# A change to a kernel

A Trainium2 kernel in Tile for eight cores. Each change is traced through the code before it is run; then its result is given, and at the end why.

## The inputs

From the reference program:

~~~python
D_MODEL = 1024
BATCH = 1
SEQ = 1024
DEPTH = 1
MIX_WIDTH = D_MODEL
ATT_WIDTH = MIX_WIDTH // 2
GMLP_WIDTH = MIX_WIDTH - ATT_WIDTH
ATT_HEAD_DIM = 64
N_ATT_HEADS = ATT_WIDTH // ATT_HEAD_DIM
N_GMLP_GROUPS = 8
GMLP_GROUP_DIM = GMLP_WIDTH // N_GMLP_GROUPS
CHUNK = 128
Q_BLOCK = 128
D_FF = 2816
CONV_WIDTH = 3
EPS = 1e-6
Q_END = ATT_WIDTH
K_END = 2 * ATT_WIDTH
V_END = 3 * ATT_WIDTH
U_END = V_END + GMLP_WIDTH
G_END = U_END + GMLP_WIDTH
IN_COLS = G_END + N_ATT_HEADS
kernel_name = "fox_gmlp_convffn_hybrid"
_drawn_inputs = setup_float32
def setup_float32(seed: int = 0) -> dict:
    key = jax.random.key(0)
    ks = jax.random.split(key, 16)
    f32 = jnp.float32
    x = jax.random.normal(ks[0], (BATCH, SEQ, D_MODEL), f32)
    norm_mix_g = 1.0 + 0.02 * jax.random.normal(ks[1], (DEPTH, D_MODEL), f32)
    w_in = jax.random.normal(ks[2], (DEPTH, D_MODEL, IN_COLS), f32) * D_MODEL ** -0.5
    b_forget = 2.0 + 0.5 * jax.random.normal(ks[3], (DEPTH, N_ATT_HEADS), f32)
    gmlp_norm_g = 1.0 + 0.02 * jax.random.normal(ks[4], (DEPTH, GMLP_WIDTH), f32)
    w_spatial = jax.random.normal(ks[5], (DEPTH, N_GMLP_GROUPS, CHUNK, CHUNK), f32) * CHUNK ** -0.5
    b_spatial = 1.0 + 0.1 * jax.random.normal(ks[6], (DEPTH, N_GMLP_GROUPS, CHUNK), f32)
    w_out = jax.random.normal(ks[7], (DEPTH, MIX_WIDTH, D_MODEL), f32) * MIX_WIDTH ** -0.5
    norm_ffn_g = 1.0 + 0.02 * jax.random.normal(ks[8], (DEPTH, D_MODEL), f32)
    w_up = jax.random.normal(ks[9], (DEPTH, D_MODEL, 2 * D_FF), f32) * D_MODEL ** -0.5
    conv_w = jax.random.normal(ks[10], (DEPTH, CONV_WIDTH, 2 * D_FF), f32) * CONV_WIDTH ** -0.5
    conv_b = 0.01 * jax.random.normal(ks[11], (DEPTH, 2 * D_FF), f32)
    w_down = jax.random.normal(ks[12], (DEPTH, D_FF, D_MODEL), f32) * D_FF ** -0.5
    norm_final_g = 1.0 + 0.02 * jax.random.normal(ks[13], (D_MODEL,), f32)
    return {"x": x, "norm_mix_g": norm_mix_g, "w_in": w_in, "b_forget": b_forget,
            "gmlp_norm_g": gmlp_norm_g, "w_spatial": w_spatial, "b_spatial": b_spatial,
            "w_out": w_out, "norm_ffn_g": norm_ffn_g, "w_up": w_up, "conv_w": conv_w,
            "conv_b": conv_b, "w_down": w_down, "norm_final_g": norm_final_g}
def setup_float32(seed=0):
    import zlib
    import numpy as np
    out = dict(_drawn_inputs(seed))
    spreads = {}
    factors = {'norm_mix_g': 3.543,
     'gmlp_norm_g': 8.0,
     'norm_ffn_g': 4.552,
     'conv_b': 22.153,
     'norm_final_g': 7.537}
    for name, (base, spread) in spreads.items():
        noise = np.random.default_rng([zlib.crc32(name.encode()), seed]).standard_normal(out[name].shape)
        drawn = base * np.exp(spread * noise) if base else spread * noise
        out[name] = __import__('jax').numpy.asarray(drawn.astype(out[name].dtype))
    for name, factor in factors.items():
        out[name] = (out[name] * factor).astype(out[name].dtype)
    return out
def setup_inputs():
    return {k: jnp.asarray(v).astype(jnp.bfloat16) for k, v in setup_float32(0).items()}
~~~

## The kernel

This version passes the check below. Parts that the changes do not touch are left out, as marked.

~~~python
import concourse.bass as bass
from concourse import mybir
from concourse.libnrt import PhysicalAddress
from concourse.replica_groups import get_dma_mask_from_physical, logical_to_physical_core_id
from concourse.kernels.custom_comms.mesh import tile_mesh_allgather_device, tile_mesh_alltoall_device
AF = mybir.ActivationFunctionType
ALU = mybir.AluOpType
AX = mybir.AxisListType
BF = mybir.dt.bfloat16
F32 = mybir.dt.float32
G8 = [list(range(8))]
EPS = 1e-6
# ... lines 13 to 21 left out
def kernel(tc, ins, outs):
# ... lines 23 to 30 left out
    with tc.sbuf_pool(name="sb", bufs=1) as sb, tc.sbuf_pool(name="wk", bufs=2) as wk, tc.psum_pool(
        name="pp", bufs=8
    ) as pp, tc.manual_schedule(engines={E.PE, E.Activation, E.DVE, E.SP}):
        TAGS = {"ps": 4, "nat": 3, "po": 1}
        def ps(dt=F32, shape=(128, 512), tag="ps"):
            return pp.tile(list(shape), dt, tag=tag, name=tag, bufs=TAGS[tag])
        identf = sb.tile([128, 128], F32, name="identf")
        ident = sb.tile([128, 128], BF, name="ident")
        triu = sb.tile([128, 128], F32, name="triu")
        onesf = sb.tile([128, 128], F32, name="onesf")
        onesb = sb.tile([1, 128], BF, name="onesb")
        maskq = sb.tile([128, 128], BF, name="maskq")
        pairs = sb.tile([128, 128], F32, name="pairs")
        quads = sb.tile([128, 128], F32, name="quads")
        epst = sb.tile([128, 1], F32, name="epst")
        zb = sb.tile([128, 512], BF, name="zb")
        w_in_sb = sb.tile([128, 8, 321], BF, name="w_in_sb", tag="early0")
        w_out_sb = sb.tile([128, 8, 1024], BF, name="w_out_sb")
# ... lines 49 to 54 stand in the diff
        cw = sb.tile([4, 704], BF, name="cw")
        wsp = sb.tile([128, 128], BF, name="wsp")
        gate = sb.tile([1, 8], BF, name="gate")
        nc.scalar.preload_act_table_set("natural_log_exp_and_others")
        nc.sync.dma_start(out=xt[:, 0, :], in_=x[0:128, :])
        nc.sync.dma_start(out=xt[:, 1, :], in_=x[128:256, :])
        nc.sync.dma_start(out=rows[0:8, :], in_=ins["norm_mix_g"][0].rearrange("(t p) -> t p", p=128))
        nc.sync.dma_start(out=xt[:, 2, :], in_=x[256:384, :])
        nc.sync.dma_start(out=rows[8:16, :], in_=ins["norm_ffn_g"][0].rearrange("(t p) -> t p", p=128))
        nc.sync.dma_start(out=rows[16:17, :], in_=ins["b_spatial"][0])
        nc.sync.dma_start(out=xt[:, 3, :], in_=x[384:512, :])
        pid = nc.sync.partition_id()
        nc.vector.memset(zb[:], 0.0)
        nc.vector.memset(identf[:], 0.0)
        nc.vector.memset(onesf[:], 1.0)
        nc.vector.memset(onesb[:], 1.0)
        nc.vector.memset(epst[:], EPS)
        nc.gpsimd.affine_select(out=identf[:], in_=identf[:], compare_op=ALU.not_equal, fill=1.0, base=0,
                                pattern=[[-1, 128]], channel_multiplier=1)
        nc.vector.tensor_copy(ident[:], identf[:])
        nc.gpsimd.affine_select(out=maskq[:], in_=zb[:, 0:128], compare_op=ALU.is_ge, fill=NEG, base=0,
                                pattern=[[-1, 128]], channel_multiplier=1)
        nc.gpsimd.affine_select(out=triu[:], in_=onesf[:], compare_op=ALU.is_ge, fill=0.0, base=0,
                                pattern=[[1, 128]], channel_multiplier=-1)
        for m, n in ((pairs, 64), (quads, 32)):
# ... lines 80 to 89 stand in the diff
            for dst, src in ((128, 1536), (192, 2048), (256, 1024), (0, 0), (64, 512)):
                nc.sync.dma_start(out=w_in_sb[:, :, dst:dst + 64], in_=w_in_v[:, :, bass.ds(pid * 64 + src, 64)])
        nc.gpsimd.dma_start(out=prow[:, 0:64], in_=ins["gmlp_norm_g"][:, :])
        nc.gpsimd.dma_start(out=prow[:, 64:65], in_=ins["b_forget"][:, :])
        nc.gpsimd.dma_start(out=wsp[:], in_=ins["w_spatial"][0, 0])
        nc.gpsimd.dma_start(out=prow[:, 65:65 + 1024], in_=ins["norm_final_g"][:].unsqueeze(0))
        def load_cw():
            for a in range(2):
                nc.sync.dma_start(out=cw[0:3, a * 352:(a + 1) * 352],
                                  in_=ins["conv_w"][0][:, bass.ds(pid * 352 + a * 2816, 352)])
                nc.sync.dma_start(out=cw[3:4, a * 352:(a + 1) * 352],
                                  in_=ins["conv_b"][0:1, bass.ds(pid * 352 + a * 2816, 352)])
        def load_w_out(r0, r1):
            for r in range(r0, r1, 4):
                for a in range(2):
                    w_o = w_out[a * 512 + r * 64:a * 512 + r * 64 + 256, :].rearrange("(r p) n -> p r n", p=64)
                    nc.sync.dma_start(out=w_out_sb[a * 64:(a + 1) * 64, r:r + 4], in_=w_o)
        def load_w_up(k0, k1):
            w_up_v = w_up.rearrange("(t p) c -> p t c", p=128)
            for a in (1, 0):
                nc.sync.dma_start(out=w_up_sb[:, k0:k1, a * 352:(a + 1) * 352],
                                  in_=w_up_v[:, k0:k1, bass.ds(pid * 352 + a * 2816, 352)])
        def load_w_dn(r0, r1):
            for r in range(r0, r1):
                if r >= 6:
                    w_dn_sb[r] = sb.tile([128, 3, 1024], BF, name=f"wd{r}", tag=f"early{r - 6}")
                nc.sync.dma_start(out=w_dn_sb[r][:, 0:2, :],
                                  in_=w_down[r * 352:r * 352 + 256, :].rearrange("(t p) n -> p t n", p=128))
                nc.sync.dma_start(out=w_dn_sb[r][0:96, 2, :], in_=w_down[r * 352 + 256:r * 352 + 352, :])
        def hold(i, ap):
            nc.sync.dma_start(out=gate[:, i:i + 1], in_=ap)
        par = sb.tile([128, 17], F32, name="par")
        bc65 = sb.tile([128, 65], F32, name="bc65")
        wsT = sb.tile([128, 128], BF, name="wsT")
        def params0():
            p0 = ps()
            nc.tensor.matmul(p0[:, 0:17], lhsT=rows[:], rhs=ident[0:17, 0:17], start=True, stop=True)
            nc.vector.tensor_copy(par[:], p0[:, 0:17])
# ... lines 128 to 134 stand in the diff
        qa = sb.tile([66, 1024], BF, name="qa")
        ka = sb.tile([66, 1024], BF, name="ka")
        vaug = sb.tile([128, 8, 65], BF, name="vaug")
        uv = sb.tile([128, 8, 128], BF, name="uv")
        z = sb.tile([128, 8], F32, name="z")
        nlf = sb.tile([128, 8], F32, name="nlf")
# ... lines 141 to 144 left out
        mixr = [sb.tile([128, 8, 64], BF, name=f"mixr{h}") for h in range(2)]
        h2 = [sb.tile([128, 512], F32, name=f"h2_{h}") for h in range(2)]
        hs0 = sb.tile([128, 512], BF, name="hs0")
        hs = [sb.tile([128, 512], BF, name=f"hsend{h}") for h in range(2)]
        xT = [sb.tile([128, 8, 512], BF, name=f"xT{h}", tag=f"xT{h}") for h in range(2)]
        rsr = [sb.tile([128, 8, 64], F32, name=f"rsr{h}") for h in range(2)]
        hr = [sb.tile([128, 8, 512], BF, name=f"hrecv{h}") for h in range(2)]
# ... lines 152 to 162 stand in the diff
            nc.gpsimd.memset(vaug[:, :, 64:65], 1.0)
# ... lines 164 to 182 stand in the diff
            nts[key] = wk.tile([128, 512], BF, name="hn", tag="hn")
            nc.vector.tensor_scalar(nts[key][:], src, s3[:], None, ALU.mult)
        def nt_tr(key):
            tp = ps(BF, (128, 4, 2, 64), "nat")
            for d in range(4):
                nc.tensor.transpose(tp[:, d], nts[key][:, d * 128:(d + 1) * 128], ident[:])
            nts[key] = tp
        def nt_ev(key, gain, dst):
            nc.vector.tensor_tensor(dst.rearrange("p (c d f) -> p d c f", c=2, d=4), nts[key][:],
                                    gain.rearrange("p (c d) -> p d c", c=2).unsqueeze(3).to_broadcast(
                                        [128, 4, 2, 64]), ALU.mult)
        def gather(dst, src):
            tile_mesh_allgather_device(tc, dst, src, "R p f -> S p R f", replica_groups=G8)
        xs = {}
        def x_sq(t):
# ... lines 198 to 205 stand in the diff
            nc.vector.tensor_scalar(hn[:], xt[:, t, :], xs[t][:], None, ALU.mult)
            xs[t] = hn
        def x_tr(t):
            tp = ps(BF, (128, 8, 128))
            for k in range(8):
                nc.tensor.transpose(tp[:, k], xs[t][:, k * 128:(k + 1) * 128], ident[:])
            xs[t] = tp
        def x_ev(t):
            nc.vector.tensor_tensor(xT[0][:, :, t * 128:(t + 1) * 128], xs[t][:],
                                    par[:, 0:8].unsqueeze(2).to_broadcast([128, 8, 128]), ALU.mult)
        def stage0_send(h):
            nt_ev("x", par[:, 0:8], hs0[:])
            tile_mesh_allgather_device(tc, xT[h][:].rearrange("p k (r f) -> p k r f", r=8),
                                       hs0[:].rearrange("p (k f) -> p k f", k=8), "R p k f -> S p k R f",
                                       replica_groups=G8)
        def warm(n, src, tag="ps"):
            p = ps(tag=tag)
            for i in range(n):
                nc.tensor.matmul(p[:], lhsT=zb[:, 0:128], rhs=src, start=(i == 0), stop=(i == n - 1))
        pns = {}
        def nat(h, t, k0=0, k1=8):
            if t % 2 == 0 and k0 == 0:
                pns[h, t // 2] = ps(F32, (128, 2, 193), "nat")
            pn = pns[h, t // 2]
            for kt in range(k0, k1):
                nc.tensor.matmul(pn[:, t % 2, :], lhsT=xT[h][:, kt, t * 128:(t + 1) * 128],
                                 rhs=w_in_sb[:, kt, 128:321], start=(kt == 0), stop=(kt == 7))
        def zadd(h, tt):
            T = 4 * h + 2 * tt
            nc.vector.tensor_scalar(z[:, T:T + 2], pns[h, tt][:, :, 192], bc65[:, 64:65], None, ALU.add)
        def vcopy(h):
            for tt in range(2):
                T = 4 * h + 2 * tt
                nc.vector.tensor_copy(vaug[:, T:T + 2, 0:64], pns[h, tt][:, :, 128:192])
        def gelu(h, tt):
            T = 4 * h + 2 * tt
            nc.scalar.activation(uv[:, T:T + 2, :], pns[h, tt][:, :, 0:128], AF.Gelu_apprx_tanh)
        def qk(h, k0, k1):
            if k0 == 0:
                pns[h, "q"] = ps()
            for kt in range(k0, k1):
                nc.tensor.matmul(pns[h, "q"][:], lhsT=w_in_sb[:, kt, 0:128], rhs=xT[h][:, kt, :],
                                 start=(kt == 0), stop=(kt == 7))
        def qk_out(h, i):
            cols = slice(h * 512, h * 512 + 512)
            pq = pns[h, "q"]
            if i == 0:
                nc.scalar.mul(qa[0:64, cols], pq[0:64, :], 0.125)
            else:
                nc.scalar.copy(ka[0:64, cols], pq[64:128, :])
        def forget1(h):
            t4 = slice(4 * h, 4 * h + 4)
            ab = wk.tile([128, 4], F32, name="ab", tag="ab")
            ex = wk.tile([128, 4], F32, name="ex", tag="ex")
            ln = wk.tile([128, 4], F32, name="ln", tag="ln")
            mn = wk.tile([128, 4], F32, name="mn", tag="mn")
            nc.vector.tensor_scalar(mn[:], z[:, t4], 0.0, None, ALU.min)
            nc.vector.scalar_tensor_tensor(ab[:], mn[:], 2.0, z[:, t4], ALU.mult, ALU.subtract)
            nc.scalar.activation(ex[:], ab[:], AF.Exp)
            nc.scalar.activation(ln[:], ex[:], AF.Ln, bias=1.0)
            pns[h, "f"] = (ln, mn)
        def forget2(h):
            t4 = slice(4 * h, 4 * h + 4)
            ln, mn = pns[h, "f"]
            nc.vector.tensor_tensor(nlf[:, t4], ln[:], mn[:], ALU.subtract)
            nc.vector.tensor_tensor_scan(pref[:, 4 * h + 1:4 * h + 5], onesf[:, 0:4], nlf[:, t4],
                                         pref[:, 4 * h:4 * h + 1], ALU.mult, ALU.add)
        def forget3(h):
            t4 = slice(4 * h, 4 * h + 4)
            pc = ps()
# ... lines 276 to 279 left out
        def crow_mm(h):
            pr = ps()
            for t in range(4):
                nc.tensor.matmul(pr[64:66, t * 128:(t + 1) * 128], lhsT=chl[:, 4 * h + t, :], rhs=ident[:],
                                 start=True, stop=True)
            pns[h, "c"] = pr
        def crow_out(h):
            nc.vector.tensor_copy(ka[64:66, h * 512:h * 512 + 512], pns[h, "c"][64:66, :])
        vns = [None, None]
        def gmlp1a_v(h):
            t4 = slice(4 * h, 4 * h + 4)
            sq = wk.tile([128, 4, 64], F32, name="sq", tag="sq")
            nc.gpsimd.tensor_tensor(sq[:], uv[:, t4, 64:128], uv[:, t4, 64:128], ALU.mult)
            sg_ss = wk.tile([128, 4], F32, name="sg_ss", tag="sg_ss")
            nc.vector.reduce_sum(sg_ss[:], sq[:], axis=AX.X)
            pns[h, "ss"] = sg_ss
            vg = wk.tile([128, 4, 64], F32, name="vg", tag="vg")
            nc.gpsimd.tensor_tensor(vg[:], uv[:, t4, 64:128], bc65[:, 0:64].unsqueeze(1).to_broadcast([128, 4, 64]),
                                    ALU.mult)
# ... lines 299 to 305 stand in the diff
            nc.gpsimd.tensor_tensor(vns[h][:], pns[h, "vg"][:],
                                    pns[h, "rs"][:].unsqueeze(2).to_broadcast([128, 4, 64]), ALU.mult)
        def gmlp2(h):
            t4 = slice(4 * h, 4 * h + 4)
            pm = ps(F32, (128, 4, 64), "nat")
            nc.tensor.matmul(pm[:], lhsT=wsT[:], rhs=vns[h][:], start=True, stop=True)
            nc.vector.scalar_tensor_tensor(mixN[h][:, :, 64:128], pm[:], par[:, 16:17], uv[:, t4, 0:64], ALU.add,
                                           ALU.mult)
        pts, ptTs, pos = {}, {}, [None, None]
        def att_s(h, i):
            T = 4 * h + i
            parts = []
            for c in range(h + 1):
                w = 512 if c < h else (i + 1) * 128
                p = ps()
                nc.tensor.matmul(p[:, 0:w], lhsT=qa[:, T * 128:T * 128 + 128], rhs=ka[:, c * 512:c * 512 + w],
                                 start=True, stop=(c < h))
                if c == h:
                    nc.tensor.matmul(p[:, w - 128:w], lhsT=ident[:], rhs=maskq[:], start=False, stop=True)
                parts.append((p, c, w))
            pts[h, i] = parts
        def att_m(h, i):
            mx = wk.tile([128, 2], F32, name="mx", tag="mx", bufs=4)
            for p, c, w in pts[h, i]:
                nc.vector.reduce_max(mx[:, c:c + 1], p[:, 0:w], axis=AX.X, negate=True)
            if h:
                nc.vector.tensor_tensor(mx[:, 0:1], mx[:, 0:1], mx[:, 1:2], ALU.min)
            pts[h, i, "m"] = mx
        def att_e(h, i):
            pt = wk.tile([128, 1024], BF, name="pt", tag="pt", bufs=3)
            for p, c, w in pts[h, i]:
                nc.scalar.activation(pt[:, c * 512:c * 512 + w], p[:, 0:w], AF.Exp, bias=pts[h, i, "m"][:, 0:1])
            pts[h, i] = pt
        def att_t(h, i):
            n = 4 * h + i + 1
            tp = ps(BF, (128, 1024), "nat" if h else "ps")
            for j in range(n):
                nc.tensor.transpose(tp[:, j * 128:(j + 1) * 128], pts[h, i][:, j * 128:(j + 1) * 128], ident[:])
            pts[h, i] = tp
        def att_c(h, i):
            n = 4 * h + i + 1
            pT = wk.tile([128, 1024], BF, name="ptT", tag="ptT", bufs=3)
            if h and i < 1:
                nc.scalar.copy(pT[:, 0:n * 128], pts[h, i][:, 0:n * 128])
# ... lines 350 to 352 left out
        def att_v(h, i):
            n = 4 * h + i + 1
            if i == 0:
                pos[h] = ps(F32, (128, 4, 65), "po")
# ... lines 357 to 359 left out
        def finish_att(h):
            rec = wk.tile([128, 4], F32, name="rec", tag="rec")
            nc.vector.reciprocal(rec[:], pos[h][:, :, 64])
            nc.vector.tensor_tensor(mixN[h][:, :, 0:64], pos[h][:, :, 0:64],
                                    rec[:].unsqueeze(2).to_broadcast([128, 4, 64]), ALU.mult)
        def finish_mix(h):
            tp = ps(BF, (128, 4, 128))
            for t in range(4):
                nc.tensor.transpose(tp[:, t, :], mixN[h][:, t, :], ident[:])
            nc.vector.tensor_copy(mixT[h][:].rearrange("p (a b) -> p a b", a=4), tp[:])
        def exchange1(h):
            tile_mesh_alltoall_device(tc, mixr[h][:], mixT[h][:].rearrange("p (s f) -> p s f", s=8),
                                      "R p S f -> S p R f", replica_groups=G8)
        s1s, s3s = [None, None], [None, None]
        def stage3_mm(h, r0=0, r1=8):
            if r0 == 0:
# ... lines 376 to 402 stand in the diff
                                                    repeat="R p f -> S p R f")
                i1 = cc.remote_dma_broadcast_einops(rsr[h][:], s3s[h][:], remote_sem=cc.sems[1],
                                                    repeat="R p f -> S p R f")
                cc.wait_inc(cc.sems[0], i0, acquire=[hr[h][:]])
                cc.wait_inc(cc.sems[1], i1, acquire=[rsr[h][:]])
        def conv_params():
            pw = ps()
            for ct in range(6):
                n = 96 if ct % 3 == 2 else 128
                c0 = (ct // 3) * 352 + (ct % 3) * 128
                nc.tensor.matmul(pw[0:n, ct * 4:ct * 4 + 4], lhsT=cw[:, c0:c0 + n], rhs=ident[0:4, 0:4], start=True,
                                 stop=True)
            for a in range(2):
                nc.vector.tensor_copy(cwT[:, a * 3:a * 3 + 2, :].rearrange("p a b -> p (a b)"),
                                      pw[:, a * 12:a * 12 + 8])
# ... lines 418 to 438 stand in the diff
            n = 96 if ft == 2 else 128
            c0 = a * 352 + ft * 128
            if k0 == 0:
# ... lines 442 to 530 stand in the diff
        x_sq(1)
# ... lines 532 to 538 stand in the diff
        x_tr(1)
        x_ev(0)
        warm(2, zb[:])
        x_sq(3)
        x_hn(2)
# ... lines 544 to 559 stand in the diff
        zadd(0, 0)
# ... lines 561 to 569 stand in the diff
        forget2(0)
        forget3(0)
        qk(0, 6, 8)
        crow_mm(0)
        nc.scalar.preload_act_table_set("gelu_apprx_tanh_and_others")
# ... lines 575 to 577 left out
        gelu(0, 0)
        gelu(0, 1)
        nc.scalar.preload_act_table_set("natural_log_exp_and_others")
        conv_params()
        warm(1, zb[:])
        att_s(0, 0)
        att_s(0, 1)
        att_m(0, 0)
        att_e(0, 0)
        att_s(0, 2)
        att_m(0, 1)
        att_e(0, 1)
        att_s(0, 3)
        nat(1, 0)
        att_m(0, 2)
        att_e(0, 2)
        att_m(0, 3)
        att_e(0, 3)
# ... lines 596 to 601 left out
        nat(1, 1)
# ... lines 603 to 611 left out
        nat(1, 2, 0, 3)
# ... lines 613 to 615 left out
        nat(1, 2, 3, 8)
        finish_att(0)
        nat(1, 3, 0, 2)
        finish_mix(0)
        exchange1(0)
        hold(2, mixr[0][0:1, 0, 0:1])
        load_w_up(0, 8)
# ... lines 623 to 660 stand in the diff
        att_s(1, 3)
        att_e(1, 2)
        att_m(1, 3)
        att_t(1, 1)
        att_c(1, 1)
# ... lines 666 to 735 stand in the diff
~~~

## The check

Each version is built for the chip and then run in the instruction-level simulator with its race detector on. The run must end, and the outputs must be finite and agree with the reference within bounds. A version can fail by a data race, a semaphore race, a deadlock, NaN or inf, wrong values, a read of memory that it has not written, or a refusal by the build. The simulator fills memory that was never written with NaN and refuses most reads of bytes that still belong to an earlier tile. Tile gives a tile its slot at its first write; tiles of one tag take their slots in the order in which the code first writes them, while other ready work may be reordered; a deadlock over slots is found when the kernel is built.

## Change 1, to the kernel above

~~~diff
--- before.py
+++ after.py
@@ -49,6 +49,7 @@
         w_up_sb = sb.tile([128, 8, 704], BF, name="w_up_sb")
         w_dn_sb = [sb.tile([128, 3, 1024], BF, name=f"wd{r}") for r in range(6)] + [None, None]
         xt = sb.tile([128, 4, 1024], BF, name="xt", tag="early1")
+        xrp = sb.tile([128, 512], BF, name="xrp")
         xr = [sb.tile([128, 512], BF, name=f"xr{h}") for h in range(2)]
         rows = sb.tile([17, 128], BF, name="rows")
         prow = sb.tile([1, 1024 + 65], BF, name="prow")
@@ -80,10 +81,14 @@
             for a in range(0, 128, n):
                 nc.gpsimd.tensor_copy(m[a:a + n, :].rearrange("p (b f) -> p b f", f=n),
                                       identf[a:a + n, a:a + n].unsqueeze(1).to_broadcast([n, 128 // n, n]))
+        def load_xrp():
+            for c in range(2):
+                nc.sync.dma_start(out=xrp[c * 64:(c + 1) * 64, :],
+                                  in_=x[bass.ds(pid * 64 + 512, 64), c * 512:(c + 1) * 512])
         def load_xr(h):
-            for c in range(2):
-                nc.sync.dma_start(out=xr[h][c * 64:(c + 1) * 64, :],
-                                  in_=x[bass.ds(pid * 64 + h * 512, 64), c * 512:(c + 1) * 512])
+            v = x[bass.ds(pid * 64 + h * 512, 64), :].rearrange("(q p) (c n) -> c p q n", q=2, c=4)
+            for c in range(4):
+                nc.sync.dma_start(out=xr[h][c * 32:(c + 1) * 32, :].rearrange("p (q n) -> p q n", q=2), in_=v[c])
         w_in_v = w_in.rearrange("(t p) c -> p t c", p=128)
         def load_w_in():
             nc.sync.dma_start(out=w_in_sb[:, :, 320:321], in_=w_in_v[:, :, bass.ds(pid + 2560, 1)])
@@ -128,7 +133,8 @@
         def params1():
             p1 = ps()
             nc.tensor.matmul(p1[:, 0:65], lhsT=onesb[:], rhs=prow[:, 0:65], start=True, stop=True)
-            nc.vector.tensor_copy(bc65[:], p1[:, 0:65])
+            nc.vector.tensor_scalar(bc65[:, 0:64], p1[:, 0:64], 8.0, None, ALU.mult)
+            nc.vector.tensor_copy(bc65[:, 64:65], p1[:, 64:65])
             p2 = ps(BF, (128, 1024))
             nc.tensor.transpose(p2[:, 0:128], wsp[:], ident[:])
             nc.vector.tensor_tensor(wsT[:], p2[:, 0:128], triu[:], ALU.mult)
@@ -152,11 +158,9 @@
         hc = sb.tile([128, 6, 2 + 1024], BF, name="hc")
         acts = [sb.tile([128, 3, 512], BF, name=f"acts{h}") for h in range(2)]
         actr = [sb.tile([128, 8, 3, 64], BF, name=f"actr{h}") for h in range(2)]
-        osend = [sb.tile([128, 512], BF, name="os0"), sb.tile([128, 2, 256], BF, name="os1")]
-        h2q = sb.tile([128, 2, 256], F32, name="h2q")
+        osend = [sb.tile([128, 2, 256], BF, name=f"os{h}") for h in range(2)]
         gfinq = sb.tile([128, 256], BF, name="gfinq")
         cwT = sb.tile([128, 6, 4], F32, name="cwT")
-        gfin = sb.tile([128, 512], BF, name="gfin")
         def fills():
             nc.vector.memset(pref[:, 0:1], 0.0)
             nc.gpsimd.memset(qa[64:66, :], 1.0)
@@ -164,19 +168,23 @@
             nc.gpsimd.memset(hc[:, :, 0:2], 0.0)
             for h in range(2):
                 nc.gpsimd.memset(acts[h][96:128, 2, :], 0.0)
-        def rsqrt_mean(dst, src, dim):
-            nc.scalar.activation(dst, src, AF.Ln, scale=1.0 / dim, bias=epst[:])
+        def rstd(dst, ms):
+            nc.scalar.activation(dst, ms, AF.Ln, bias=epst[:])
             nc.scalar.activation(dst, dst, AF.Exp, scale=-0.5)
-        def sumsq(src):
+        def rstd_pool(dst, ms, dim=1):
+            nc.gpsimd.tensor_scalar(dst, ms, EPS * dim, -0.5, ALU.add, ALU.pow)
+        def mean_sq(src, s1):
             junk = wk.tile([128, 512], BF, name="junk2", tag="junk2")
-            s1 = wk.tile([128, 1], F32, name="s1", tag="s1")
-            nc.scalar.activation(junk[:], src, AF.Square, accum_out=s1[:])
-            return s1
-        def row_rstd(s1, pr=None):
+            nc.scalar.activation(junk[:, 0:src.shape[-1]], src, AF.Square, scale=1.0 / 32, accum_out=s1)
+        def row_rstd(s1, pr, act=True):
             p = ps(tag="nat")
-            nc.tensor.matmul(p[:, 0:1], lhsT=(pairs if pr is None else pr)[:], rhs=s1[:], start=True, stop=True)
+            nc.tensor.matmul(p[:, 0:1], lhsT=pr[:], rhs=s1[:], start=True, stop=True)
             s3 = wk.tile([128, 1], F32, name="s3", tag="s3")
-            rsqrt_mean(s3[:], p[:, 0:1], 1024.0)
+            if act:
+                rstd(s3[:], p[:, 0:1])
+            else:
+                nc.vector.tensor_copy(s3[:], p[:, 0:1])
+                rstd_pool(s3[:], s3[:])
             return s3
         nts = {}
         def nt_hn(key, src, s3):
@@ -198,8 +206,8 @@
             junk = wk.tile([128, 1024], BF, name="junk4", tag="ptT", bufs=3)
             s1 = wk.tile([128, 1], F32, name="s1x", tag="s1x", bufs=4)
             s3 = wk.tile([128, 1], F32, name="s3x", tag="s3x", bufs=4)
-            nc.scalar.activation(junk[:], xt[:, t, :], AF.Square, accum_out=s1[:])
-            rsqrt_mean(s3[:], s1[:], 1024.0)
+            nc.scalar.activation(junk[:], xt[:, t, :], AF.Square, scale=1.0 / 32, accum_out=s1[:])
+            rstd(s3[:], s1[:])
             xs[t] = s3
         def x_hn(t):
             hn = wk.tile([128, 1024], BF, name="hn4", tag="pt", bufs=3)
@@ -299,7 +307,7 @@
             pns[h, "vg"] = vg
         def gmlp1a_s(h):
             rs = wk.tile([128, 4], F32, name="sg_rs", tag="sg_rs")
-            rsqrt_mean(rs[:], pns[h, "ss"][:], 64.0)
+            rstd_pool(rs[:], pns[h, "ss"][:], 64)
             pns[h, "rs"] = rs
         def gmlp1b(h):
             vns[h] = wk.tile([128, 4, 64], BF, name="vn", tag="vn")
@@ -376,27 +384,42 @@
                 s1s[h] = ps()
             p = s1s[h]
             for r in range(r0, r1):
-                for c in range(2):
-                    nc.tensor.matmul(p[c * 64:(c + 1) * 64, :], lhsT=mixr[h][:, r, :],
-                                     rhs=w_out_sb[:, r, c * 512:(c + 1) * 512], start=(r == 0), stop=(r == 7))
+                for q in range(2):
+                    for c in range(4):
+                        nc.tensor.matmul(p[c * 32:(c + 1) * 32, q * 256:(q + 1) * 256],
+                                         lhsT=mixr[h][:, r, q * 32:(q + 1) * 32],
+                                         rhs=w_out_sb[:, r, c * 256:(c + 1) * 256], start=(r == 0), stop=(r == 7),
+                                         tile_position=(0, c * 32))
         def stage3_add(h):
             hn = wk.tile([128, 512], BF, name="hn", tag="hn")
             nc.vector.tensor_tensor(hn[:], s1s[h][:], xr[h][:], ALU.add)
             nts[h] = hn
         def stage3_sq(h):
-            s3s[h] = sumsq(nts[h][:])
+            s3s[h] = wk.tile([128, 2], F32, name="s12", tag="s12")
+            for q in range(2):
+                mean_sq(nts[h][:, q * 256:(q + 1) * 256], s3s[h][:, q:q + 1])
         def stage3_h2(h):
             nc.vector.tensor_tensor(h2[h][:], s1s[h][:], xr[h][:], ALU.add)
+        def stage3_tr(h):
+            tp = ps(BF, (128, 4, 4, 32), "nat")
+            for d in range(4):
+                nc.tensor.transpose(tp[:, d], nts[h][:, d * 128:(d + 1) * 128], ident[:])
+            nts[h] = tp
+        def stage3_ev(h):
+            g = par[:, 8:16].rearrange("p (c j) -> p j c", c=4).unsqueeze(3).to_broadcast([128, 2, 4, 32])
+            for q in range(2):
+                nc.vector.tensor_tensor(hs[h][:, q * 256:(q + 1) * 256].rearrange("p (j c r) -> p j c r", j=2, c=4),
+                                        nts[h][:, 2 * q:2 * q + 2], g, ALU.mult)
         def stage3_rs(h):
-            sp = wk.tile([128, 64], F32, name="sp", tag="sp")
-            nc.vector.tensor_scalar(sp[:], pairs[:, 0:64], s3s[h][:], None, ALU.mult)
+            sp = wk.tile([128, 2, 32], F32, name="sp", tag="sp")
+            nc.vector.tensor_tensor(sp[:], quads[:, 0:32].unsqueeze(1).to_broadcast([128, 2, 32]),
+                                    s3s[h][:].unsqueeze(2).to_broadcast([128, 2, 32]), ALU.mult)
             p = ps(tag="nat")
             nc.tensor.matmul(p[:, 0:64], lhsT=onesf[:], rhs=sp[:], start=True, stop=True)
             rsb = wk.tile([128, 64], F32, name="rsb", tag="rsb")
-            rsqrt_mean(rsb[:], p[:, 0:64], 1024.0)
+            nc.vector.tensor_copy(rsb[:], p[:, 0:64])
+            rstd_pool(rsb[:], rsb[:])
             s3s[h] = rsb
-        def stage3_ev(h):
-            nt_ev(h, par[:, 8:16], hs[h][:])
         def stage3_send(h):
             with tc.collective(replica_groups=G8, shared_outs=[hr[h][:], rsr[h][:]], sems=2) as cc:
                 i0 = cc.remote_dma_broadcast_einops(hr[h][:], hs[h][:], remote_sem=cc.sems[0],
@@ -418,21 +441,10 @@
                 nc.vector.tensor_copy(cwT[0:96, a * 3 + 2, :], pw[0:96, a * 12 + 8:a * 12 + 12])
         def gain_params():
             pg = ps()
-            for c in range(2):
-                nc.tensor.matmul(pg[c * 64:(c + 1) * 64, :], lhsT=onesb[:, 0:64],
-                                 rhs=prow[:, 65 + c * 512:65 + (c + 1) * 512], start=True, stop=True)
-            nc.scalar.copy(gfin[:], pg[:])
-            pg = ps()
             for c in range(4):
                 nc.tensor.matmul(pg[c * 32:(c + 1) * 32, 0:256], lhsT=onesb[:, 0:32],
                                  rhs=prow[:, 65 + c * 256:65 + (c + 1) * 256], start=True, stop=True)
             nc.scalar.copy(gfinq[:], pg[:, 0:256])
-        def split_h2():
-            for q in range(2):
-                for c in range(4):
-                    nc.sync.dma_start(out=h2q[c * 32:(c + 1) * 32, q, :],
-                                      in_=h2[1][(c // 2) * 64 + q * 32:(c // 2) * 64 + q * 32 + 32,
-                                                (c % 2) * 256:(c % 2) * 256 + 256])
         ys = {}
         ups = {}
         def up_mm(h, ft, a, k0=0, k1=8):
@@ -442,89 +454,94 @@
                 ups[h, ft, a] = ps()
             for kt in range(k0, k1):
                 nc.tensor.matmul(ups[h, ft, a][0:n, :], lhsT=w_up_sb[:, kt, c0:c0 + n],
-                                 rhs=hr[h][:, :, kt * 64:(kt + 1) * 64], start=(kt == 0), stop=(kt == 7))
-        def up_post(h, ft, a):
+                                 rhs=hr[h][:].rearrange("p R (q j c r) -> p c j R q r", q=2, j=2, c=4)[:, kt // 2, kt % 2],
+                                 start=(kt == 0), stop=(kt == 7))
+        def rows_of(a, ft):
+            return 96 if ft == 2 else 128
+        def up_hc(h, ft, a):
             b = 2 + h * 512
-            n = 96 if ft == 2 else 128
+            n = rows_of(a, ft)
+            nc.vector.tensor_tensor(hc[0:n, a * 3 + ft, b:b + 512], ups[h, ft, a][0:n, :],
+                                    rsr[h][0:n].rearrange("p r f -> p (r f)"), ALU.mult)
+        def up_y0(h, ft, a):
+            b = 2 + h * 512
+            n = rows_of(a, ft)
             ct = a * 3 + ft
-            p = ups[h, ft, a]
-            nc.vector.tensor_tensor(hc[0:n, ct, b:b + 512], p[0:n, :],
-                                    rsr[h][0:n].rearrange("p r f -> p (r f)"), ALU.mult)
             y0 = wk.tile([128, 512], BF, name="y0", tag="y0")
+            nc.scalar.activation(y0[0:n], hc[0:n, ct, b:b + 512], AF.Identity, scale=cwT[0:n, ct, 2:3],
+                                 bias=cwT[0:n, ct, 3:4])
+            ys[h, ft, a] = y0
+        def up_y12(h, ft, a):
+            b = 2 + h * 512
+            n = rows_of(a, ft)
+            ct = a * 3 + ft
             y1 = wk.tile([128, 512], BF, name="y1", tag="y1")
             y2 = wk.tile([128, 512], BF, name="y2", tag="y2")
-            nc.scalar.activation(y0[0:n], hc[0:n, ct, b:b + 512], AF.Identity, scale=cwT[0:n, ct, 2:3], bias=cwT[0:n, ct, 3:4])
-            nc.vector.scalar_tensor_tensor(y1[0:n], hc[0:n, ct, b - 1:b + 511], cwT[0:n, ct, 1:2], y0[0:n],
+            nc.vector.scalar_tensor_tensor(y1[0:n], hc[0:n, ct, b - 1:b + 511], cwT[0:n, ct, 1:2], ys[h, ft, a][0:n],
                                            ALU.mult, ALU.add)
             nc.vector.scalar_tensor_tensor(y2[0:n], hc[0:n, ct, b - 2:b + 510], cwT[0:n, ct, 0:1], y1[0:n],
                                            ALU.mult, ALU.add)
-            ys[a] = y2
-        def up(h, ft, a):
+            ys[h, ft, a] = y2
+        def up_a(h, ft, a):
             up_mm(h, ft, a)
-            up_post(h, ft, a)
-        def glu(h, ft):
-            n = 96 if ft == 2 else 128
+            up_hc(h, ft, a)
+            up_y0(h, ft, a)
+        def glu_s(h, ft):
+            n = rows_of(1, ft)
             sl = wk.tile([128, 512], BF, name="sl", tag="sl")
-            nc.scalar.activation(sl[0:n], ys[1][0:n], AF.Silu)
-            nc.vector.tensor_tensor(acts[h][0:n, ft, :], sl[0:n], ys[0][0:n], ALU.mult)
-        def stage4(h):
-            for ft in range(3):
-                up(h, ft, 1)
-                up(h, ft, 0)
-                glu(h, ft)
+            nc.scalar.activation(sl[0:n], ys[h, ft, 1][0:n], AF.Silu)
+            ys[h, ft, 1] = sl
+        def glu_m(h, ft):
+            n = rows_of(0, ft)
+            nc.vector.tensor_tensor(acts[h][0:n, ft, :], ys[h, ft, 1][0:n], ys[h, ft, 0][0:n], ALU.mult)
         def exchange3(h):
             tile_mesh_alltoall_device(tc, actr[h][:], acts[h][:].rearrange("p t (s f) -> p t s f", s=8),
                                       "R p t S f -> S p R t f", replica_groups=G8)
         fin = {}
-        def stage5(key, r0, r1):
-            half, q = key
-            w = 64 if half == 0 else 32
-            n = 512 if half == 0 else 256
-            if r0 == 0:
+        def stage5(key, rs=range(8), ts=(0, 1, 2)):
+            h, q = key
+            if key not in fin:
                 fin[key] = ps()
             p = fin[key]
-            for r in range(r0, r1):
-                for t in range(3):
+            for r in rs:
+                for t in ts:
                     k = 96 if t == 2 else 128
-                    for c in range(128 // w):
-                        nc.tensor.matmul(p[c * w:(c + 1) * w, 0:n], lhsT=actr[half][0:k, r, t, q * w:q * w + w],
-                                         rhs=w_dn_sb[r][0:k, t, c * n:(c + 1) * n], start=(r == 0 and t == 0),
-                                         stop=(r == 7 and t == 2), tile_position=(0, c * w))
+                    for c in range(4):
+                        nc.tensor.matmul(p[c * 32:(c + 1) * 32, 0:256], lhsT=actr[h][0:k, r, t, q * 32:q * 32 + 32],
+                                         rhs=w_dn_sb[r][0:k, t, c * 256:(c + 1) * 256], start=(r == 0 and t == 0),
+                                         stop=(r == 7 and t == 2), tile_position=(0, c * 32))
         def stage5_sq(key):
-            half, q = key
-            n = 512 if half == 0 else 256
-            h3 = wk.tile([128, 512], F32, name="h3", tag="pt", bufs=3)
-            nc.vector.tensor_tensor(h3[:, 0:n], fin[key][:, 0:n], h2[0][:] if half == 0 else h2q[:, q, :], ALU.add)
-            junk = wk.tile([128, 512], BF, name="junk2", tag="junk2")
+            h, q = key
+            h3 = wk.tile([128, 256], F32, name="h3", tag="pt", bufs=3)
             s1 = wk.tile([128, 1], F32, name="s1", tag="s1")
-            nc.scalar.activation(junk[:, 0:n], h3[:, 0:n], AF.Square, accum_out=s1[:])
+            nc.vector.tensor_tensor(h3[:], fin[key][:, 0:256], h2[h][:, q * 256:(q + 1) * 256], ALU.add)
+            mean_sq(h3[:], s1[:])
             fin[key] = (h3, s1)
         def stage5_out(key):
-            half, q = key
-            n = 512 if half == 0 else 256
+            h, q = key
             h3, s1 = fin[key]
-            s3 = row_rstd(s1, pairs if half == 0 else quads)
-            dst = osend[0][:] if half == 0 else osend[1][:, q, :]
-            nc.vector.scalar_tensor_tensor(dst, h3[:, 0:n], s3[:], gfin[:] if half == 0 else gfinq[:], ALU.mult,
-                                           ALU.mult)
-        def send_root(cc, i, dst, src):
+            s3 = row_rstd(s1, quads, h == 1)
+            nc.vector.scalar_tensor_tensor(osend[h][:, q, :], h3[:], s3[:], gfinq[:], ALU.mult, ALU.mult)
+        arrive = [xT[h][:].rearrange("p r (q n) -> q p r n", q=2) for h in range(2)]
+        def send_root(cc, keys):
+            sends, waits = keys
             for arm in tc.SwitchCoreId([mybir.EngineType.Pool]):
                 rank = arm.logical % 8
                 root = PhysicalAddress.from_phys(
                     logical_to_physical_core_id(arm.logical - rank, arm.node_id_4), node_id=arm.node_id_4)
-                cc.remote_dma(dst[:, rank, :], src, remote_sem=cc.sems[i], pid=root.pnc,
-                              routing_id=root.rid,
-                              dma_engine_mask=get_dma_mask_from_physical(arm.pa.phys, root.phys))
+                for h, q in sends:
+                    cc.remote_dma(arrive[h][q][:, rank, :], osend[h][:, q, :], remote_sem=cc.sems[2 + 2 * h + q],
+                                  pid=root.pnc, routing_id=root.rid,
+                                  dma_engine_mask=get_dma_mask_from_physical(arm.pa.phys, root.phys))
                 if rank == 0:
-                    cc.wait_inc(cc.sems[i], 96, acquire=[dst])
-        def store0():
-            for c in range(2):
-                o = out[0:512, c * 512:(c + 1) * 512].rearrange("(r p) n -> p r n", p=64)
-                nc.sync.dma_start(out=o, in_=hr[0][c * 64:(c + 1) * 64])
-        def store_q(q, engs):
-            o = out[512:1024, :].rearrange("(r q p) (c n) -> q c p r n", q=2, p=32, c=4)
+                    for h, q in waits:
+                        cc.wait_inc(cc.sems[2 + 2 * h + q], 96, acquire=[arrive[h][q]])
+        def store(key):
+            h, q = key
+            o = out[h * 512:(h + 1) * 512, :].rearrange("(r q p) (c n) -> q c p r n", q=2, p=32, c=4)[q]
             for c in range(4):
-                engs[c % len(engs)].dma_start(out=o[q, c], in_=hr[1][c * 32:(c + 1) * 32, :, q * 256:(q + 1) * 256])
+                (nc.sync if c % 2 == 0 or key != (1, 1) else nc.scalar).dma_start(
+                    out=o[c], in_=arrive[h][q][c * 32:(c + 1) * 32])
         fills()
         warm(8, zb[:])
         x_sq(0)
@@ -532,7 +549,7 @@
         x_hn(0)
         params0()
         x_tr(0)
-        load_xr(1)
+        load_xrp()
         load_w_in()
         x_sq(2)
         x_hn(1)
@@ -544,16 +561,17 @@
         x_tr(2)
         x_ev(1)
         warm(2, zb[:])
-        xr1s = sumsq(xr[1][:])
+        xr1s = wk.tile([128, 1], F32, name="s1", tag="s1")
+        mean_sq(xrp[:], xr1s[:])
         x_hn(3)
         x_tr(3)
         x_ev(2)
-        xr1s = row_rstd(xr1s)
+        xr1s = row_rstd(xr1s, pairs)
         params1()
         nat(0, 0)
         nat(0, 1)
         x_ev(3)
-        nt_hn("x", xr[1][:], xr1s)
+        nt_hn("x", xrp[:], xr1s)
         nat(0, 2)
         nat(0, 3)
         nt_tr("x")
@@ -561,9 +579,10 @@
         zadd(0, 1)
         forget1(0)
         stage0_send(1)
-        load_xr(0)
         load_cw()
         load_w_out(0, 4)
+        load_xr(0)
+        load_xr(1)
         hold(0, xT[1][0:1, 0, 0:1])
         load_w_out(4, 8)
         qk(0, 0, 6)
@@ -623,38 +642,37 @@
         nat(1, 3, 2, 8)
         zadd(1, 1)
         forget1(1)
-        qk(1, 0, 6)
+        qk(1, 0, 8)
         forget2(1)
         forget3(1)
-        qk(1, 6, 8)
         nc.scalar.preload_act_table_set("gelu_apprx_tanh_and_others")
-        gelu(1, 0)
-        gelu(1, 1)
+        stage3_mm(0, 0, 3)
         crow_mm(1)
         qk_out(1, 0)
         qk_out(1, 1)
         crow_out(1)
-        nc.scalar.preload_act_table_set("natural_log_exp_and_others")
-        stage3_mm(0)
+        gelu(1, 0)
+        gelu(1, 1)
+        nc.scalar.preload_act_table_set("exp_and_others")
+        stage3_mm(0, 3, 8)
         vcopy(1)
         gmlp1a_v(1)
+        att_s(1, 0)
         stage3_add(0)
         stage3_sq(0)
-        att_s(1, 0)
-        nt_tr(0)
+        stage3_tr(0)
+        att_m(1, 0)
+        stage3_ev(0)
+        att_e(1, 0)
         att_s(1, 1)
         stage3_h2(0)
-        stage3_ev(0)
-        att_m(1, 0)
+        att_m(1, 1)
         stage3_rs(0)
-        att_e(1, 0)
-        att_m(1, 1)
         stage3_send(0)
-        warm(3, zb[:], "nat")
+        att_s(1, 2)
+        att_e(1, 1)
         gmlp1a_s(1)
         gmlp1b(1)
-        att_s(1, 2)
-        att_e(1, 1)
         att_t(1, 0)
         att_c(1, 0)
         att_m(1, 2)
@@ -666,70 +684,112 @@
         att_v(1, 0)
         gmlp2(1)
         att_e(1, 3)
+        nc.scalar.preload_act_table_set("silu_and_others")
         att_v(1, 1)
         att_t(1, 2)
         att_c(1, 2)
+        up_mm(0, 0, 1, 0, 2)
         att_t(1, 3)
         att_v(1, 2)
         att_c(1, 3)
-        up_mm(0, 0, 1, 0, 2)
+        up_mm(0, 0, 1, 2, 4)
         att_v(1, 3)
-        up_mm(0, 0, 1, 2, 4)
+        up_mm(0, 0, 1, 4, 6)
         finish_att(1)
-        up_mm(0, 0, 1, 4, 5)
+        up_mm(0, 0, 1, 6, 8)
         finish_mix(1)
-        up_mm(0, 0, 1, 5, 8)
         exchange1(1)
         hold(4, hr[0][0:1, 0, 0:1])
         load_w_dn(0, 2)
         hold(3, mixr[1][0:1, 0, 0:1])
         load_w_dn(2, 4)
-        up_post(0, 0, 1)
-        up_mm(0, 0, 0)
+        up_hc(0, 0, 1)
+        up_y0(0, 0, 1)
+        up_a(0, 0, 0)
+        up_y12(0, 0, 1)
+        glu_s(0, 0)
         stage3_mm(1)
         stage3_add(1)
         stage3_sq(1)
-        up_mm(0, 1, 1, 0, 3)
-        nt_tr(1)
+        up_y12(0, 0, 0)
+        up_mm(0, 1, 1, 0, 4)
+        stage3_tr(1)
+        stage3_ev(1)
+        up_mm(0, 1, 1, 4, 8)
+        stage3_rs(1)
         stage3_h2(1)
-        stage3_ev(1)
-        up_mm(0, 1, 1, 3, 6)
-        stage3_rs(1)
-        up_mm(0, 1, 1, 6, 8)
         stage3_send(1)
-        up_mm(0, 1, 0)
-        up_post(0, 0, 0)
-        glu(0, 0)
-        up_post(0, 1, 1)
-        up_post(0, 1, 0)
-        glu(0, 1)
-        up(0, 2, 1)
-        up(0, 2, 0)
-        glu(0, 2)
+        glu_m(0, 0)
+        up_hc(0, 1, 1)
+        up_y0(0, 1, 1)
+        up_a(0, 1, 0)
+        up_y12(0, 1, 1)
+        glu_s(0, 1)
+        up_a(0, 2, 1)
+        up_y12(0, 1, 0)
+        glu_m(0, 1)
+        up_a(0, 2, 0)
+        up_y12(0, 2, 1)
+        glu_s(0, 2)
+        gain_params()
+        up_y12(0, 2, 0)
+        glu_m(0, 2)
         exchange3(0)
         hold(5, hr[1][0:1, 0, 0:1])
-        split_h2()
         load_w_dn(4, 8)
-        gain_params()
-        stage4(1)
-        exchange3(1)
-        nc.scalar.preload_act_table_set("natural_log_exp_and_others")
-        with tc.collective(replica_groups=G8, shared_outs=[hr[0][:], hr[1][:]], sems=3) as cc:
-            A, B, C = (0, 0), (1, 0), (1, 1)
-            stage5(A, 0, 8)
-            stage5_sq(A)
-            stage5(B, 0, 5)
-            stage5_out(A)
-            send_root(cc, 0, hr[0][:], osend[0][:])
-            store0()
-            stage5(B, 5, 8)
-            stage5_sq(B)
-            stage5(C, 0, 5)
-            stage5_out(B)
-            send_root(cc, 1, hr[1][:, :, 0:256], osend[1][:, 0, :])
-            store_q(0, [nc.sync])
-            stage5(C, 5, 8)
-            stage5_sq(C)
-            stage5_out(C)
-            send_root(cc, 2, hr[1][:, :, 256:512], osend[1][:, 1, :])
-            store_q(1, [nc.sync, nc.scalar])
+        A0, A1, B0, B1 = (0, 0), (0, 1), (1, 0), (1, 1)
+        with tc.collective(replica_groups=G8, shared_outs=[actr[1][:], xT[0][:], xT[1][:]], sems=6) as cc:
+            def act_send(i, t0, t1):
+                return cc.remote_dma_broadcast_einops(
+                    actr[1][:, :, t0:t1, :], acts[1][:, t0:t1, :].rearrange("p t (s f) -> p t s f", s=8),
+                    remote_sem=cc.sems[i], rearrange="R p t S f -> S p R t f")
+            up_a(1, 0, 1)
+            up_a(1, 0, 0)
+            up_y12(1, 0, 1)
+            glu_s(1, 0)
+            up_a(1, 1, 1)
+            up_y12(1, 0, 0)
+            glu_m(1, 0)
+            up_a(1, 1, 0)
+            up_y12(1, 1, 1)
+            glu_s(1, 1)
+            stage5(A0)
+            up_y12(1, 1, 0)
+            glu_m(1, 1)
+            i0 = act_send(0, 0, 2)
+            stage5_sq(A0)
+            up_mm(1, 2, 1, 0, 4)
+            stage5_out(A0)
+            up_mm(1, 2, 1, 4, 8)
+            send_root(cc, ([A0], []))
+            cc.wait_inc(cc.sems[0], i0, acquire=[actr[1][:, :, 0:2, :]])
+            up_hc(1, 2, 1)
+            up_y0(1, 2, 1)
+            up_a(1, 2, 0)
+            up_y12(1, 2, 1)
+            glu_s(1, 2)
+            up_y12(1, 2, 0)
+            glu_m(1, 2)
+            nc.scalar.preload_act_table_set("natural_log_exp_and_others")
+            i1 = act_send(1, 2, 3)
+            stage5(A1)
+            stage5_sq(A1)
+            stage5(B0, range(4), (0, 1))
+            stage5_out(A1)
+            send_root(cc, ([A1], [A0]))
+            cc.wait_inc(cc.sems[1], i1, acquire=[actr[1][:, :, 2:3, :]])
+            store(A0)
+            stage5(B0, range(4, 8), (0, 1))
+            stage5(B1, range(8), (0, 1))
+            stage5(B0, range(8), (2,))
+            stage5_sq(B0)
+            stage5(B1, range(6), (2,))
+            stage5_out(B0)
+            stage5(B1, range(6, 8), (2,))
+            stage5_sq(B1)
+            send_root(cc, ([B0], [A1]))
+            store(A1)
+            stage5_out(B1)
+            send_root(cc, ([B1], [B0, B1]))
+            store(B0)
+            store(B1)
~~~

### Trace

1. The hunks in order:
- `xrp` is added (1 KiB per partition). `load_xrp` uses the old layout; `load_xr` becomes four 32-partition blocks by two halves.
- `bc65[:, 0:64]` is scaled by 8.
- `h2q` and `gfin` go; `osend` becomes two [128, 2, 256] tiles.
- `rstd`, `rstd_pool` and `mean_sq` replace `rsqrt_mean` and `sumsq`.
- `stage3_mm` writes `p[c*32.., q*256..]` in one "ps" bank. New `stage3_tr`, rewritten `stage3_ev` and `stage3_rs`; `s12` is [128, 2].
- `up_mm` reads `hr` through a new view; `up_post` and `glu` are split.
- `stage5` runs four keys of 256 columns. Results arrive in `xT` instead of `hr`, six semaphores in one collective.
- Load, attention and FFN order is changed.

2. Scaling. Does the 1/1024 survive? `mean_sq` squares `x/32`, so it sums x²/1024, and `pairs` or `quads` add the blocks of one row. `rstd` is then exp(-0.5 ln(ms+eps)). For the gmlp, `rstd_pool(rs, ss, 64)` gives (ss + 64 eps)^-0.5, an eighth of the wanted value, and `bc65` carries the 8. Consistent.

3. `rstd_pool` operands. `nc.gpsimd.tensor_scalar(dst, ms, ...)` is given `s3`, `rsb` or `sg_ss`, all SBUF; the PSUM values are first copied by `nc.vector.tensor_copy`. The Trainium skill's PSUM page forbids GpSimd a PSUM operand, and none is given here.

4. `xr` and `xrp`. Who writes them first? `load_xrp` is issued before `mean_sq(xrp[:], ...)`, and its two trips fill partitions 0-63 and 64-127. `load_xr(0)` and `load_xr(1)` stand before `stage3_add(0)`. For c=0 the view is p=32, q=2, n=256 into partitions 0-31; for c=3, partitions 96-127. Each row q*32+p lands at column q*256, the layout of `stage3_mm`. All bytes are written under the names read.

5. Layout downstream of stage 3. `tp[:, d]` with d = 2q+j holds column j*128+m of block c, for partition (c, r). `stage3_ev` writes (j, c, r) at q*256. `up_mm` views `(q j c r) -> p c j R q r` and takes `kt // 2, kt % 2`. Model column block kt is c=kt//2, j=kt%2: kt=0 gives (0,0), kt=5 gives (2,1), kt=7 gives (3,1). The gain `par[:, 8:16]` split `(c j)` agrees. Tokens run R, q, r, and `rsr` has 64 columns q*32+r. Indices match.

6. `stage3_mm` accumulation. The question is whether two accumulation groups are open in one bank × quadrant. `s1s[h] = ps()` is [128, 512] F32, 2048 bytes, one whole bank. The loop is r outside, then q, then c, with `start=(r == 0)`.
 - r=0, q=0, c=0: start, partitions 0-31, columns 0-255. Bits of quadrant 0 are cleared, then set on columns 0-255. c=1..3 do the same in quadrants 1 to 3.
 - r=0, q=1, c=0: start, partitions 0-31, columns 256-511. The Trainium skill's PSUM page states that a first matmul clears the bits over the whole 2 KiB bank on the quadrants it writes, whichever bytes it writes. The bits of columns 0-255 in quadrant 0 are cleared; their data stays.
 - r=1, q=0, c=0: no start, columns 0-255, bits clear: the product overwrites the r=0 partial sum. r=1, q=1: bits set, it adds.
 - r=4: both halves add. r=7: both add, stop.
 So columns 0-255 hold the sum over r=1..7, and columns 256-511 hold r=0..7. TensorE matmuls complete in program order, so every schedule gives this.

7. Does anything restore the lost term? `stage3_add` reads `s1s[h][:]` plus `xr[h]`, `stage3_h2` the same; neither adds r=0 again. The split call `stage3_mm(0, 0, 3)` then `(0, 3, 8)` keeps the same order at r=0 and r=1. `stage3_mm(1)` repeats it. Rows q=0, 32 of 64 per core and half, lose source core 0's attention and gmlp channels.

8. Size of the error. The missing term is one of eight contraction blocks of `w_out`. The gmlp gain is about 8, so the mixture is not small beside x. It enters the residual, the FFN norm and the final norm with a gain near 7.5. Finite, and about an eighth of the mixture's variance in half the rows: large against bf16 rounding.

9. Other groups sharing a bank. `nat` runs t even to the end before t odd starts. `stage5` now has one column range 0:256 per quadrant, `start=(r == 0 and t == 0)`; B0 issues r=0-3 with t=0,1 first, then r=4-7, then t=2, so the single start comes first. B1 sits in its own tile. `gain_params` matmuls are each start and stop.

10. PSUM slots. With 4 "ps" slots, `s1s[0]` is held from `stage3_mm(0, 0, 3)` to `stage3_h2(0)`. `att_s(1, 0)` takes two and `att_s(1, 1)` two more; the latter's second waits for `att_e(1, 0)`, which is written earlier. No cycle is seen.

11. The tail. `actr[1]` arrives in two parts, `sems[0]` for t 0-1 and `sems[1]` for t=2; each `wait_inc` stands before the `stage5` calls that read that part. Root semaphores are 2 + 2h + q, so 2 to 5, one per key, six in all. `arrive` lies in `xT`, last read by `nat(1)` and `qk(1)`, and `xT` is named in `shared_outs`. `A0` is acquired before `store(A0)`, `A1` before `store(A1)`, B0 and B1 before theirs. Closed on the printed lines.

12. Weighing. On a chip, by the PSUM page, the cleared bits in `stage3_mm` are certain on every schedule, raise no error and leave finite numbers. Nothing else printed fails earlier. The forecast is an output mismatch from the q=0 half of the stage 3 sum; the remaining doubt is how exactly the simulator models the cleared region.

Verdict before the run: it gives wrong values (chance of passing: 10 in 100).

### Result

The version was refused by the build.

~~~text
AssertionError: tensor_scalar on nc.gpsimd: op0=add and op1=pow must each be one of bypass, add, subtract, mult, max, min, is_equal, is_gt, is_ge, is_le, is_lt, the Pool engine's TENSOR_SCALAR op set (neuron-cc: NCC_IXCG966 "Instruction engine check failed (Pool)"; a bit-vector op pair is a Vector-engine-only form there, NCC_IBIR766). not_equal and the bit-vector ops run on nc.vector.tensor_scalar; divide, pow, mod and abs_max on neither engine's tensor_scalar
~~~

## Trying a fix

The message refuses `tensor_scalar` on `nc.gpsimd` with op0=add, op1=pow: pow runs on neither engine's `tensor_scalar`. The only such call is in `rstd_pool`, which the change added; `row_rstd`, `gmlp1a_s` and `stage3_rs` all use it. Step 3 judged its operands, not its operation. A repair can supply (ms + EPS * dim)^-0.5 with allowed operations and keep the factor 8 of `bc65` valid. Pool keeps the add; ACT takes Ln and Exp with scale -0.5, as in `rstd`, so all callers are mended at once. The preload before `stage3_mm(0, 3, 8)` then names the set holding both functions. The hidden fault of step 6 is mended too: `start` at q=1 clears the bits of q=0, so only q=0 of r=0 may start.

~~~diff
--- before.py
+++ after.py
@@ -173,5 +173,7 @@
             nc.scalar.activation(dst, dst, AF.Exp, scale=-0.5)
         def rstd_pool(dst, ms, dim=1):
-            nc.gpsimd.tensor_scalar(dst, ms, EPS * dim, -0.5, ALU.add, ALU.pow)
+            nc.gpsimd.tensor_scalar(dst, ms, EPS * dim, None, ALU.add)
+            nc.scalar.activation(dst, dst, AF.Ln)
+            nc.scalar.activation(dst, dst, AF.Exp, scale=-0.5)
         def mean_sq(src, s1):
             junk = wk.tile([128, 512], BF, name="junk2", tag="junk2")
@@ -389,5 +391,5 @@
                         nc.tensor.matmul(p[c * 32:(c + 1) * 32, q * 256:(q + 1) * 256],
                                          lhsT=mixr[h][:, r, q * 32:(q + 1) * 32],
-                                         rhs=w_out_sb[:, r, c * 256:(c + 1) * 256], start=(r == 0), stop=(r == 7),
+                                         rhs=w_out_sb[:, r, c * 256:(c + 1) * 256], start=(r == 0 and q == 0), stop=(r == 7),
                                          tile_position=(0, c * 32))
         def stage3_add(h):
@@ -654,5 +656,5 @@
         gelu(1, 0)
         gelu(1, 1)
-        nc.scalar.preload_act_table_set("exp_and_others")
+        nc.scalar.preload_act_table_set("natural_log_exp_and_others")
         stage3_mm(0, 3, 8)
         vcopy(1)
~~~

No pow is left, and exp(-0.5 ln(ms + EPS * dim)) is the same value, so `bc65` still fits. In `stage3_mm` the q=0 start clears each quadrant's bank bits; q=1 at r=0 finds them clear and overwrites, and later r add. Risks: Ln and Exp now stand between Silu calls and rely on table loads being placed there, as the kernel before the change did; the check may judge the stop flags differently; the new tail is untried. Chance of passing: 62 in 100.

The patched version stopped with an error in the simulator.

~~~text
concourse.bass_interp.WorkerFailure: Worker process crashed during simulation: 1 (exit code 1), 2 (exit code 1), 3 (exit code 1), 4 (exit code 1), 5 (exit code 1), 6 (exit code 1), 7 (exit code 1), 8 (exit code 1)
Worker 1 raised RuntimeError: I-668: start=False matmul into ps_596 outside an open accumulation group in that PSUM bank (none started, already stopped, or the data belongs to another group): missing start=True?
(The other workers' errors are in this exception's `raised`, and on stderr.)
~~~

### A second try, on top of the first

The refusal of pow is gone; the first try's patch of step 6's hidden fault fell short. The message rejects a start=False matmul into ps_596 outside an open group of its bank. `ps_596` is likely the tile of `stage3_mm`: there q=1 at r=0 has no start of its own, and at r=7 q=0 stops before q=1 adds once more. With a start of its own, q=1 would clear the bits of the unfinished q=0. A repair must finish q=0 over r=0..7 before q=1 starts, which the split by r forbids. So q becomes the outer loop and the two calls split by q, as `nat` finishes one t before the next starts. Two banks would serve too, but cost another "ps" slot. `stage5` and `up_mm` keep one column range per tile.

~~~diff
--- before.py
+++ after.py
@@ -382,14 +382,14 @@
                                       "R p S f -> S p R f", replica_groups=G8)
         s1s, s3s = [None, None], [None, None]
-        def stage3_mm(h, r0=0, r1=8):
-            if r0 == 0:
+        def stage3_mm(h, qs=(0, 1)):
+            if 0 in qs:
                 s1s[h] = ps()
             p = s1s[h]
-            for r in range(r0, r1):
-                for q in range(2):
+            for q in qs:
+                for r in range(8):
                     for c in range(4):
                         nc.tensor.matmul(p[c * 32:(c + 1) * 32, q * 256:(q + 1) * 256],
                                          lhsT=mixr[h][:, r, q * 32:(q + 1) * 32],
-                                         rhs=w_out_sb[:, r, c * 256:(c + 1) * 256], start=(r == 0 and q == 0), stop=(r == 7),
+                                         rhs=w_out_sb[:, r, c * 256:(c + 1) * 256], start=(r == 0), stop=(r == 7),
                                          tile_position=(0, c * 32))
         def stage3_add(h):
@@ -649,5 +649,5 @@
         forget3(1)
         nc.scalar.preload_act_table_set("gelu_apprx_tanh_and_others")
-        stage3_mm(0, 0, 3)
+        stage3_mm(0, (0,))
         crow_mm(1)
         qk_out(1, 0)
@@ -657,5 +657,5 @@
         gelu(1, 1)
         nc.scalar.preload_act_table_set("natural_log_exp_and_others")
-        stage3_mm(0, 3, 8)
+        stage3_mm(0, (1,))
         vcopy(1)
         gmlp1a_v(1)
~~~

Each quadrant now holds one open group at a time: q=0 starts at r=0 and stops at r=7, then the start of q=1 clears bits only, so the finished sums stay. Tile and slot counts do not change, and `stage3_add` still reads after both calls. What remains is the tail, which the run may not have reached: the partial sends, the reuse of `xT` and its root semaphores could still hold a race. Chance of passing: 75 in 100.

The patched version passed the check.

The run confirms the two mends together, not on a chip; the table-set hunk was not tested alone. The patch cures both faults. It gives up taking these Ln and Exp off ScalarE and splitting `stage3_mm(0)` by r. Of "A repair must finish q=0 over r=0..7": not a must. By the PSUM page the first try's start flags already give right sums on a chip, where the stop flag has no effect: q=1 finds its bits clear at r=0 and overwrites. What fell short there was only the simulator's group rule. One shared group, with its stop moved to r=7, q=1, may satisfy that rule too. At r=0 the group of q=0 is open, so "already stopped" can fit only r=7; the message does not say which matmul it met. Of "as the kernel before the change did": that kernel relied on a placed table load for the switch to Silu, but no Ln or Exp stood between its Silu calls.

## Why change 1 failed

The rule that decides the case comes from the message: it limits which ALU operations `tensor_scalar` accepts, whatever memory the operands lie in. Before the change `rsqrt_mean` used Ln and Exp on ScalarE, and no printed line used `pow`. The call that raised is likely `gmlp1a_s(0)`, in lines left out, because `finish_mix(0)` needs its result.

The second fault rests on the Trainium skill's PSUM page: a start clears the bits of the whole bank on the quadrants it writes, so two groups open at once there cannot both start. For these matmuls the simulator adds, as its message puts it, that one without a start must not come outside an open accumulation group in that PSUM bank. Before the change each quadrant of the bank held one group of 512 columns.

On a chip. The build refuses this version, so no program exists and nothing reaches a chip.

The trace in hindsight. Step 3 went wrong. It took up `nc.gpsimd.tensor_scalar(dst, ms, ...)`, cutting the quotation off before `ALU.add, ALU.pow`, and tested only the memory of the operands. That check is right, but the operation was assumed legal although the full line was printed. Step 2 also took the `pow` as given while checking its arithmetic, which is correct.

Steps 6 to 8 name a second fault, and the PSUM page bears out its rule. No run shows the wrong values they forecast: the build stopped the first version, and the first try had already changed the start flags. Its run stopped on the group flags instead. The patched version closes the q=0 group before q=1 starts. Step 12's "Nothing else printed fails earlier" was false, and its forecast of wrong values missed the refusal by the build.

To carry over. When a change moves arithmetic to another engine's instruction, check each ALU operation against what that instruction accepts, as well as where its operands live; a build refusal comes before any wrong value. When one PSUM bank holds two column ranges, check both the start and the stop flags of each.
